# A change to a kernel

A Trainium2 kernel in raw Bass. Each change is traced through the code before it is run; then its result is given, and at the end why.

## The inputs

From the reference program:

~~~python
D_MODEL = 1024
BATCH = 1
SEQ = 512
DEPTH = 1
SSM_WIDTH = 512
SSM_GROUP = 16
SSM_GROUPS = SSM_WIDTH // SSM_GROUP
SSM_STATE = 64
DT_MIN = 0.001
DT_MAX = 0.1
N_HEADS = 8
N_KV_HEADS = 2
HEAD_DIM = 64
Q_PER_KV = N_HEADS // N_KV_HEADS
ATTN_WIDTH = N_HEADS * HEAD_DIM
KV_WIDTH = N_KV_HEADS * HEAD_DIM
WINDOW = 128
BLOCK = 128
SPLITS = (SSM_WIDTH,
          SSM_WIDTH + ATTN_WIDTH,
          SSM_WIDTH + ATTN_WIDTH + KV_WIDTH,
          SSM_WIDTH + ATTN_WIDTH + 2 * KV_WIDTH,
          SSM_WIDTH + ATTN_WIDTH + 2 * KV_WIDTH + D_MODEL)
IN_COLS = SSM_WIDTH + ATTN_WIDTH + 2 * KV_WIDTH + 2 * D_MODEL
N_GROUPS = 4
EXPERTS_PER_GROUP = 4
N_EXPERTS = N_GROUPS * EXPERTS_PER_GROUP
TOP_K = 2
D_EXPERT = 256
EPS = 1e-6
NEG = -1e30
kernel_name = "hybrid_s5_swa_sink_hmoe"
~~~

The reference program's inputs, by name, type and shape:

~~~text
x: float32 [1, 512, 1024]
norm_mix: float32 [1, 1024]
w_in: float32 [1, 1024, 3328]
ssm_lam_re: float32 [1, 32, 64]
ssm_lam_im: float32 [1, 32, 64]
ssm_log_dt: float32 [1, 32]
ssm_b_re: float32 [1, 32, 64, 16]
ssm_b_im: float32 [1, 32, 64, 16]
ssm_c_re: float32 [1, 32, 16, 64]
ssm_c_im: float32 [1, 32, 16, 64]
ssm_d: float32 [1, 512]
w_ssm_glu_val: float32 [1, 512, 1024]
w_ssm_glu_gate: float32 [1, 512, 1024]
q_norm: float32 [1, 64]
k_norm: float32 [1, 64]
attn_sinks: float32 [1, 8]
w_attn_up: float32 [1, 512, 1024]
w_out: float32 [1, 1024, 1024]
norm_ffn: float32 [1, 1024]
w_coarse: float32 [1, 1024, 4]
w_fine: float32 [1, 1024, 16]
w_expert_up: float32 [1, 16, 1024, 512]
w_expert_down: float32 [1, 16, 256, 1024]
~~~

## The kernel

This version passes the check below. Parts that the changes do not touch are left out, as marked.

~~~python
import math
from contextlib import ExitStack
import concourse.bass as bass
from concourse import mybir
F32 = mybir.dt.float32
F32R = mybir.dt.float32r
I32 = mybir.dt.int32
U32 = mybir.dt.uint32
ALU = mybir.AluOpType
ACT = mybir.ActivationFunctionType
AX_X = mybir.AxisListType.X
P = 128
EPS = 1e-6
MAGIC = 1.5 * 2.0 ** 23
TWO_PI_HIGH = 6.28125
TWO_PI_LOW = 2.0 * math.pi - TWO_PI_HIGH
HIDE = 1e30
GELU_IN = math.sqrt(2.0 / math.pi)
GELU_CUBE = 0.044715
def hybrid_layer(nc, x, norm_mix, w_in, lam_re, lam_im, log_dt, b_re, b_im, c_re, c_im, d_skip,
                 w_glu_val, w_glu_gate, q_norm, k_norm, sinks, w_attn_up, w_out, norm_ffn,
                 w_coarse, w_fine, w_up, w_down, out):
    SEQ, D = x.shape[1], x.shape[2]
    DC = D // P
    TT = SEQ // P
    SSM_W = d_skip.shape[1]
    CT_ = SSM_W // P
    GROUPS, STATE = lam_re.shape[1], lam_re.shape[2]
    GCH = b_re.shape[3]
    ST = GROUPS * STATE // P
    SPC = ST // CT_
    SUB = 4
    CH = SEQ // SUB
    TCH = 2 * GCH
    HEADS, HD = sinks.shape[1], q_norm.shape[1]
    KVH = 2
    QPK = HEADS // KVH
    AW = HEADS * HD
    KW = KVH * HD
    NG = w_coarse.shape[2]
    NE = w_fine.shape[2]
    EPG = NE // NG
    DE = w_down.shape[2]
    UP_N = 2 * DE
    CAP = P
    MORE = SEQ // CAP - 1
    LISTS = [0, 2, NE // 2, NE]
    NQ = TT * KVH
    assert CH == P and TCH * SUB == P and SPC * TCH == P and HD * 2 == P and UP_N == 512
    h2_rows = nc.dram_tensor("h2_rows", [SEQ, D], F32, kind="Internal").ap()
    out_rows = out[0]
    with ExitStack() as ctx:
        def sb(name, shape, dt=F32):
            return ctx.enter_context(nc.sbuf_tensor(name, shape, dt))
        def sem(name):
            return ctx.enter_context(nc.semaphore(name))
        SLOT = DC * 512
        DOWN = 2 * D
        SSM_FLOATS = 2 * 512 + 2 * 512 + 2 * SPC * (SUB + 1) * TCH + 512 + 2 * 512 + 2 * 512 + 2 * 512 + 6 * 512
        PIECE = DC * 256
# ... lines 61 to 70 left out
        def part(name, start, size, /, **dims):
            o = at[name] + start
            v = arenas[0][:, o:o + size] if name in front else arenas[1][:, o - n_front:o - n_front + size]
            if dims:
                v = v.rearrange("row (%s) -> row %s" % (" ".join(dims), " ".join(dims)),
                                **{k: d for k, d in list(dims.items())[1:]})
            return v
        def rounded(name, where, start, shape):
            return nc.alloc_sbuf_tensor_at(name, shape, F32R, offset=arena_at + 4 * (at[where] + start))
# ... lines 80 to 88 left out
        m_high = rounded("m_high", "gs", 0, [P, DC, SEQ])
        m_low = rounded("m_low", "ga", 0, [P, DC, SEQ])
        down = [part("ssm", s * DOWN, DOWN, k=2, n=D) for s in range(4)]
        up_high = [rounded(f"up_high{s}", "gs", s * SLOT, [P, SLOT]) for s in range(2)]
# ... lines 93 to 110 left out
        def R(i):
            return part("att", i * P, P)[0:ST, :]
# ... lines 113 to 118 left out
        def spart(name, start=0, size=None, /, **dims):
            return part("ssm", ssm[name][0] + start, size or ssm[name][1], **dims)
        Bre, Bim = (spart(n, s=ST, c=TCH) for n in ("Bre", "Bim"))
        Cre, Cim = (spart(n, s=ST, c=TCH) for n in ("Cre", "Cim"))
        NCL = SPC * (SUB + 1) * TCH
# ... lines 124 to 139 left out
        act_e = [part("ssm", 4 * DOWN + 1024 + 256 * i, 256) for i in range(2)]
        pick = [rounded(f"pick{i}", "rot", 512 * i, [P, TT, CAP])[:] for i in range(2)]
        ident = sb("ident", [P, P])
        before = sb("before", [P, P])
# ... lines 144 to 187 left out
        def bank(name):
            return ctx.enter_context(nc.psum_tensor(name, [P, 512], F32))
        pj = [bank("pj0"), bank("pj1")]
        tp = [bank("tp0"), bank("tp1")]
        sc = [bank("sc0"), bank("sc1")]
# ... lines 193 to 228 left out
        mg_full, mg_act, mg_free, merged_done = (sem(n) for n in ("mg_full", "mg_act", "mg_free", "merged_done"))
        x2_done = sem("x2_done")
        n2_done, h2_scaled, h2T_done, lg_full = (sem(n) for n in ("n2_done", "h2_scaled", "h2T_done", "lg_full"))
        h2_stored = [sem(f"h2_stored{t}") for t in range(TT)]
# ... lines 233 to 239 left out
        up_high_done, up_low_done = sem("up_high_done"), sem("up_low_done")
# ... lines 241 to 267 left out
        def uses(order, key):
            n = order.index(key)
            return n, n % 2, n // 2
# ... lines 271 to 275 left out
        NP = len(pieces)
        P_U, P_QKV, P_G, P_M, P_OUT = 0, 2, 5, 5 + DC, 5 + 2 * DC
        NOUT = NP - P_OUT
        SPLITS = {0: P_QKV + 2, TT + 1: P_G}
        on_pool = [n for n in range(NP) if n == 0 or P_G < n < P_M]
        on_dve = [n for n in range(NP) if n not in on_pool]
        def split_place(n):
            if P_QKV < n < P_G:
                return 4 + n - P_QKV - 1
            return n % 2 if n < P_OUT + 2 else 2 + n % 2
        ring = [part(name, o, SLOT) for name, o in (places[split_place(P_OUT + e)] for e in range(4))]
        up_low = [rounded(f"up_low{e}", *places[split_place(P_OUT + e)], [P, SLOT]) for e in range(4)]
        def piece_size(n):
            return 3 * 512 if pieces[n][0] == "merge" else PIECE
        def piece_used(eng, n):
            if n < P_QKV:
                eng.wait_ge(pj_full, pj_order.index(("u", 2 * n + 1)) + 1)
            elif n < P_G:
                eng.wait_ge(pj_full, pj_order.index(("qkv", TT - 1 if n == P_QKV else 2 * TT - 1)) + 1)
            elif n < P_M:
                eng.wait_ge(pj_full, pj_order.index(("gate", 2 * (n - P_G) + 1)) + 1)
            elif n < P_OUT:
                eng.wait_ge(mg_full, 3 * (n - P_M + 1))
            else:
                eng.wait_ge(pj_full, n_pj + NOUT * (TT - 1) + (n - P_OUT) // 2 * 2 + 2)
        def low_ready(eng, n):
            if n in on_pool:
                eng.wait_ge(low_done_p, on_pool.index(n) + 1)
            else:
                eng.wait_ge(low_done_v, on_dve.index(n) + 1)
        def piece_loads(n):
            return sum(16 * (3 if pieces[j][0] == "merge" else 1) for j in range(n % 2, n + 1, 2))
        def split_high(n):
            nc.scalar.wait_ge(raw_loaded[n % 2], piece_loads(n))
            if n >= P_OUT + 2:
                piece_used(nc.scalar, P_OUT - 1)
            elif P_QKV < n < P_G:
                nc.scalar.wait_ge(tp_full, tp_order.index(("ct", 1)) + 1)
            elif n >= 2:
                piece_used(nc.scalar, n - 4 if P_G <= n < P_G + 2 else n - 2)
            z = piece_size(n)
            nc.scalar.activation(w_high[split_place(n)][:, 0:z], raw[n % 2][:, 0:z], ACT.Copy).then_inc(high_done, 1)
        def split_low(eng, n):
            eng.wait_ge(high_done, n + 1)
            z = piece_size(n)
            s = split_place(n)
            eng.tensor_tensor(w_low[s][:, 0:z], raw[n % 2][:, 0:z], w_high[s][:, 0:z].bitcast(F32), ALU.subtract
                              ).then_inc(low_done_p if n in on_pool else low_done_v, 1)
        def half(h):
            return slice(h * SLOT // 2, (h + 1) * SLOT // 2)
        def piece_w(n, /, **dims):
            z = piece_size(n)
            pat = "p (%s) -> p %s" % (" ".join(dims), " ".join(dims))
            return [w[split_place(n)][:, 0:z].rearrange(pat, **dims) for w in (w_high, w_low)]
        def zy_parts(dst):
            early = slice(0, SEQ - P)
            return [(dst[:, 0:CT_ - 1, :], zT[:, 0:CT_ - 1, :]), (dst[:, CT_:, early], qT[:, :, early]),
                    (dst[:, CT_:, SEQ - P:], qT[:, :, SEQ - P:]), (dst[:, CT_ - 1, :], zT[:, CT_ - 1, :])]
        def merge_banks(m):
            return [pj[0], sc[0], mb[0]] if m % 2 == 0 else [pj[1], sc[1], mb[1]]
        def merge_tmp(m):
            return part("att", (m % 2) * 1536, 1536, f=3, t=SEQ)
        def bc(v, shape):
            return v.broadcast_to(shape)
# ... lines 340 to 421 left out
        def _(g):
            n_pool = [0]
            def link(ins):
                n_pool[0] += 1
                ins.then_inc(pool_chain, 1)
                g.wait_ge(pool_chain, n_pool[0])
# ... lines 428 to 434 left out
            def inverse_root(dst, src, width, ready, n, done):
                g.wait_ge(ready, n)
                g.tensor_tensor(dst, src, half_col[:, 0:width], ALU.pow).then_inc(done, 1)
# ... lines 438 to 443 left out
            g.iota(slot_no[:], pattern=[[1, CAP]], base=0, channel_multiplier=0,
                   allow_small_or_imprecise_dtypes=True).then_inc(const_ready, 1)
            g.iota(tok_id[:], pattern=[[P, TT]], base=0, channel_multiplier=1,
                   allow_small_or_imprecise_dtypes=True).then_inc(const_ready, 1)
            g.iota(e_no[:], pattern=[[1, NE]], base=0, channel_multiplier=0,
                   allow_small_or_imprecise_dtypes=True).then_inc(const_ready, 1)
            g.iota(e_rev[:], pattern=[[-1, NE]], base=NE, channel_multiplier=0,
                   allow_small_or_imprecise_dtypes=True).then_inc(const_ready, 1)
            link(g.iota(dist_raw, pattern=[[1, 2 * P]], base=-P, channel_multiplier=-1,
                        allow_small_or_imprecise_dtypes=True))
            link(g.affine_select(out=dist_raw, in_=dist_raw, compare_op=ALU.is_ge, fill=-HIDE, base=P,
                                 pattern=[[-1, 2 * P]], channel_multiplier=1))
# ... lines 456 to 489 left out
            for j in range(2 * TT):
                H = KVH if j < TT else HEADS
# ... lines 492 to 499 left out
            def gather(e):
                if e >= 2:
                    g.wait_ge(xt_full, 2 * (e - 1))
                g.indirect_dma_start(xg[e % 2], None, h2_rows,
                                     bass.IndirectOffsetOnAxis(idx_all[:, e:e + 1], 0)).then_inc(gathered[e % 2], 16)
            def add_rows(e):
                g.wait_ge(y_scaled, 2 * (e + 1))
                if e:
                    g.wait_ge(y_added, 16 * e)
                g.indirect_dma_start(out_rows, bass.IndirectOffsetOnAxis(idx_all[:, e:e + 1], 0), y_out[e % 2], None,
                                     compute_op=ALU.add).then_inc(y_added, 16)
            for t in range(TT):
                g.wait_ge(h2_stored[t], 16)
            for e in range(NE):
                if e == 5:
                    g.wait_ge(x2_stored, 16 * TT)
                if e >= 5:
                    add_rows(e - 5)
                if e in LISTS:
                    g.wait_ge(idx_done, LISTS.index(e) + 1)
                gather(e)
            for e in range(NE - 5, NE):
# ... lines 522 to 536 left out
        def _(act):
# ... lines 538 to 562 left out
            for c in range(CT_):
                n, b, _ = uses(pj_order, ("u", c))
                act.wait_ge(pj_full, n + 1)
                act.activation(uT[:, c].rearrange("p j n -> p n j"), pj[b][:].rearrange("p (n j) -> p n j", j=SUB),
                               ACT.Copy).then_inc(pj_free[b], 1)
                act.wait_ge(pj_free[b], uses(pj_order, ("u", c))[2] + 1)
# ... lines 569 to 572 left out
            for j in range(2 * TT):
                n, b, _ = uses(pj_order, ("qkv", j))
                W = KW if j < TT else AW
                act.wait_ge(pj_full, n + 1)
                if j >= 2:
                    act.wait_ge(qk_norm, j - 1)
                act.activation(qk_sq[j % 2][:, 0:W // HD, :], pj[b][:, 0:W], ACT.Square).then_inc(qk_evac, 1)
                if j < TT:
                    act.activation(v_tok[:, j, :], pj[b][:, KW:2 * KW], ACT.Copy).then_inc(v_done, 1)
                act.activation(qk_raw[j % 2][:, 0:W // HD, :], pj[b][:, 0:W], ACT.Copy).then_inc(pj_free[b], 1)
                if j in SPLITS:
                    split_high(SPLITS[j])
            for h in range(HEADS):
                act.activation(slope_eye[:, h, :], ident[:], ACT.Copy, scale=2.0 ** (-8.0 * (h + 1) / HEADS)).then_inc(slopes_done, 1)
            def high_zy(n, ready, count):
                act.wait_ge(ready, count)
                dst, src = zy_parts(h_high)[n]
                act.activation(dst, src, ACT.Copy).then_inc(zy_high, 1)
            for i in range(2 * DC + 1):
                if i < 2 * DC:
                    n, b, used = uses(pj_order, ("gate", i))
                    act.wait_ge(pj_full, n + 1)
                    dst = ts_gate[:, i, :] if i < DC else ta_gate[:, i - DC, :]
                    act.activation(dst, pj[b][:], ACT.Tanh, scale=0.5).then_inc(pj_free[b], 1)
                    if i % 2 == 0:
                        split_high(P_G + 1 + i // 2)
# ... lines 599 to 625 left out
                if i % 2 == 0 and i >= 2:
# ... lines 627 to 630 left out
                    act.activation(qT[:, 2 * kv:2 * kv + 2, blk * P:(blk + 1) * P],
                                   pj[b][:, 0:2 * P].rearrange("p (h q) -> p h q", h=2), ACT.Copy).then_inc(pj_free[b], 1)
                    act.wait_ge(pj_free[b], uses(pj_order, ("av", a))[2] + 1)
                    act.sem_inc(av_done, 1)
                    if a == NQ - 1:
                        high_zy(2, av_done, NQ)
                if i % 2 == 0 and i < 2 * DC:
                    a = i // 2
                    W = 2 * P if a >= KVH else P
# ... lines 640 to 647 left out
                if i % 2 == 0 and i < 2 * DC:
                    a = i // 2
                    W = 2 * P if a >= KVH else P
# ... lines 651 to 677 left out
            def merged_high(m):
                act.wait_ge(merged_done, m + 1)
                act.activation(m_high[:, m, :], merge_tmp(m)[:, 1, :], ACT.Copy).then_inc(m_high_done, 1)
# ... lines 681 to 691 left out
            for t in range(TT):
                act.wait_ge(x2_done, NOUT * (t + 1))
                act.activation(part("att", t % 2 * D, D), x2[:, t, :], ACT.Square, accum_out=ssq[:, TT + t:TT + t + 1]).then_inc(sq_done, 1)
                if t >= 2:
# ... lines 696 to 702 left out
            def high_up(e4, e, rnd, h):
                if h == 0:
                    act.wait_ge(ring_loaded[e4], rnd * 16 + 16)
                    if not (isinstance(e, int) and e < 2):
                        act.wait_ge(up_full, e - 1)
                act.activation(up_high[e4 % 2][:, half(h)], ring[e4][:, half(h)], ACT.Copy).then_inc(up_high_done, 1)
            def high_rows(e4, e):
                for f in range(2):
                    act.wait_ge(xt_full, e * 2 + (f + 1))
                    act.activation(xt_high[e4 % 2][:, 4 * f:4 * f + 4, :], tp[f][:].rearrange("p (k n) -> p k n", k=4),
                                   ACT.Copy).then_inc(xt_high_done, 1)
            def turned_act(e4, e):
                act.wait_ge(at_full, e + 1)
                act.activation(actT[e4 % 2], sc[1][:, 0:2 * P].rearrange("p (k n) -> p k n", k=2), ACT.Copy).then_inc(at_done, 1)
            def rows_out(e4, e):
                b = e4 % 2
                if not (isinstance(e, int) and e < 2):
                    act.wait_ge(y_added, e * 16 - 16)
                act.wait_ge(dn_full, e + 1)
                for h in range(2):
                    act.activation(y_out[b][:, h * 512:(h + 1) * 512], mb[h][:], ACT.Copy,
                                   scale=gate_all[:, bass.ds(e, 1)]).then_inc(y_scaled, 1)
            def step(r, e, rnd, before=True, two_before=True, last=False):
                n4, nrnd = (r + 1) % 4, (rnd if r < 3 else rnd + 1)
                if not last:
                    high_up(n4, e + 1, nrnd, 0)
                if two_before:
                    rows_out((r + 2) % 4, e - 2)
                if not last:
                    high_up(n4, e + 1, nrnd, 1)
                if before:
                    turned_act((r + 3) % 4, e - 1)
                act.wait_ge(up_full, e + 1)
                act.activation(th_e[r % 2], pj[r % 2][:, 0:DE], ACT.Tanh, scale=0.5).then_inc(th_done, 1)
                if not last:
                    high_rows(n4, e + 1)
# ... lines 739 to 757 left out
            with act.If(over > 0):
                act.wait_ge(y_added, 16 * NE)
                with act.Fori(0, MORE) as j:
                    with act.Fori(0, NE) as e:
                        act.wait_ge(o_up, j * NE + e + 1)
                        act.activation(th_e[0], pj[0][:, 0:DE], ACT.Tanh, scale=0.5).then_inc(o_th, 1)
                        act.wait_ge(o_at, j * NE + e + 1)
                        act.activation(actT[0], sc[1][:, 0:2 * P].rearrange("p (k n) -> p k n", k=2), ACT.Copy).then_inc(o_atd, 1)
# ... lines 766 to 771 left out
        def _(v):
            n_dve = [0]
            def mark(ins):
                n_dve[0] += 1
                ins.then_inc(dve_chain, 1)
            def settle():
                v.wait_ge(dve_chain, n_dve[0])
            def link(ins):
                mark(ins)
                settle()
            tt, ts, stt = v.tensor_tensor, v.tensor_scalar, v.scalar_tensor_tensor
            def scale_tile(t):
                v.wait_ge(rstd_done, t + 1)
                stt(xn[:, t, :], x_in[:, t, :], rstd[:, t:t + 1], mix_gain, ALU.mult, ALU.mult).then_inc(xn_done, 1)
            def norm2(t):
                if t == 0:
                    v.wait_ge(ffn_gain_loaded, 16)
                    for n in range(NP - 2, NP):
                        low_ready(v, n)
                if t >= 2:
                    v.wait_ge(h2_scaled, t - 1)
                    v.wait_ge(tp_full, n_tp + 2 * (t - 1))
                v.wait_ge(x2_done, NOUT * (t + 1))
                tt(xg[t % 2], x2[:, t, :], ffn_gain, ALU.mult).then_inc(n2_done, 1)
                v.wait_ge(sq_done, TT + t + 1)
                mean_var(ssq[:, TT + t:TT + t + 1], D)
            def norm2_turned(t):
                if t >= 2:
                    v.wait_ge(lg_full, t - 1)
                for f in range(2):
                    v.wait_ge(tp_full, n_tp + 2 * t + f + 1)
                    v.tensor_copy(xgT[t % 2][:, 4 * f:4 * f + 4, :], tp[f][:].rearrange("p (k n) -> p k n", k=4)
                                  ).then_inc(h2T_done, 1)
            def mean_var(dst, n):
                ts(dst, dst, 1.0 / n, EPS, ALU.mult, ALU.add).then_inc(var_done, 1)
# ... lines 807 to 819 left out
            def turned_low(n):
                t, f = n // 2, n % 2
                _, b, _ = uses(tp_order, ("h", t, f))
                v.wait_ge(h_high_done, n + 1)
                hs = (slice(None), slice(4 * f, 4 * f + 4), slice(t * P, (t + 1) * P))
                tt(h_low[hs], tp[b][:].rearrange("p (k n) -> p k n", k=4), h_high[hs].bitcast(F32), ALU.subtract
                   ).then_inc(tp_free[b], 1)
# ... lines 827 to 877 left out
            def cmul(dst, a, b_, tmp):
                mark(tt(tmp(0), a[0], b_[0], ALU.mult))
                mark(tt(tmp(1), a[1], b_[1], ALU.mult))
                mark(tt(tmp(2), a[0], b_[1], ALU.mult))
                mark(tt(tmp(3), a[1], b_[0], ALU.mult))
                settle()
                mark(tt(dst[0], tmp(0), tmp(1), ALU.subtract))
                mark(tt(dst[1], tmp(2), tmp(3), ALU.add))
                settle()
# ... lines 887 to 924 left out
            def qk_variance(j):
                H = KVH if j < TT else HEADS
                v.wait_ge(qk_evac, j + 1)
                link(v.tensor_reduce(qss[:, j, 0:H], qk_sq[j % 2][:, 0:H, :], AX_X, ALU.add))
                ts(qss[:, j, 0:H], qss[:, j, 0:H], 1.0 / HD, EPS, ALU.mult, ALU.add).then_inc(qk_var, 1)
# ... lines 930 to 942 left out
            def qk_turned(j):
                n, b, used = uses(tp_order, ("qkt", j))
                v.wait_ge(tp_full, n + 1)
                t = j % TT
                nh = KVH if j < TT else HEADS // 2
                src = tp[b][:, 0:nh * P].rearrange("p (h n) -> p h n", h=nh)
                if j < TT:
                    v.tensor_copy(kT[:, :, t * P:(t + 1) * P], src).then_inc(tp_free[b], 1)
                else:
                    ts(qT[:, :, t * P:(t + 1) * P], src, qg[:, 2:3], None, ALU.mult).then_inc(tp_free[b], 1)
                v.wait_ge(tp_free[b], used + 1)
                v.sem_inc(qT_done, 1)
            def input_weights(c):
                s0 = slice(c * SPC, (c + 1) * SPC)
                if c:
                    v.wait_ge(tp_full, uses(tp_order, ("w", c - 1, 1))[0] + 1)
                br, bi = Bre[:, s0], Bim[:, s0]
                mark(v.tensor_copy(w1[:, 0, :, SUB - 1, :], br))
                mark(v.tensor_copy(w1[:, 1, :, SUB - 1, :], bi))
                J = SUB - 1
                a, b_ = (bc(pw_down[:, f, :, s0].rearrange("p j (s o) -> p s j o", o=1), [P, SPC, J, TCH]) for f in range(2))
                cmul((w1[:, 0, :, 0:J, :], w1[:, 1, :, 0:J, :]), (steps(br, J), steps(bi, J)), (a, b_), lambda k: lt(k, J))
                v.sem_inc(w1_done, 1)
            def steps(w, n):
                return bc(w.rearrange("p s (o c) -> p s o c", o=1), [P, SPC, n, TCH])
            def lt(k, n):
                m = tb[k + 1] if k < 3 else weight_tmp
                return m.rearrange("p s (j c) -> p s j c", j=SUB)[:, :, 0:n, :]
# ... lines 971 to 989 left out
            def score_max(a):
                blk, kv = a // KVH, a % KVH
                W = 2 * P if blk else P
# ... lines 993 to 1002 left out
            def softmax_sum(a):
                st = lambda i: smx[:, a % 2, i, :]
                v.wait_ge(exp_done, (QPK + 1) * (a + 1))
                link(tt(st(4), st(4), st(3), ALU.add))
                v.reciprocal(st(5), st(4)).then_inc(sum_ready, 1)
            def scan_tile(c):
# ... lines 1009 to 1012 left out
                X, Y = (mb[i][:].rearrange("p (q n) -> p q n", q=SPC) for i in range(2))
# ... lines 1014 to 1027 left out
                L = slice(0, CH - 1)
# ... lines 1029 to 1042 left out
            def low_zy(n):
                v.wait_ge(zy_high, n + 1)
                dst, src = zy_parts(h_low)[n]
                tt(dst, src, zy_parts(h_high)[n][0].bitcast(F32), ALU.subtract).then_inc(zy_low, 1)
# ... lines 1047 to 1096 left out
            def merged_low(m):
                v.wait_ge(m_high_done, m + 1)
                mark(tt(m_low[:, m, :], merge_tmp(m)[:, 1, :], m_high[:, m, :].bitcast(F32), ALU.subtract))
                settle()
                v.sem_inc(m_low_done, 1)
            v.wait_ge(gates_done, 2 * DC)
            for m in range(DC):
                G, V, A = merge_banks(m)
# ... lines 1105 to 1118 left out
            for t in range(TT):
                if t:
                    norm2(t - 1)
                for p_ in range(NOUT):
                    n = NOUT * t + p_
                    if t == 0 and p_ + 1 < NOUT:
                        split_low(v, P_OUT + p_ + 1)
                    xs = x2[:, t, p_ * 256:(p_ + 1) * 256]
                    if t == 0:
                        v.wait_ge(pj_full, n_pj + n + 1)
                        got = pj[n % 2][:, 0:256]
                    else:
                        v.wait_ge(pj_full, n_pj + NOUT * t + p_ // 2 * 2 + 2)
                        got = pj[p_ // 2][:, (1 - p_ % 2) * 256:(2 - p_ % 2) * 256]
                    stt(xs, got, 0.5, xs, ALU.mult, ALU.add).then_inc(x2_done, 1)
                    if t and p_ == NOUT // 2 - 1:
                        norm2_turned(t - 1)
            norm2(TT - 1)
# ... lines 1137 to 1150 left out
            def first_max(dst, src, top, n):
                link(tt(r(11, n), src, bc(col(top), [P, TT, n]), ALU.is_equal))
                link(tt(r(11, n), r(11, n), rev(n), ALU.mult))
                link(v.tensor_reduce(s_(15), r(11, n), AX_X, ALU.max))
                link(tt(dst, r(11, n), bc(col(15), [P, TT, n]), ALU.is_equal))
# ... lines 1156 to 1199 left out
            def fill_lists(k):
                lo, hi = LISTS[k], LISTS[k + 1]
                for e in range(lo, hi):
                    if e >= 2:
                        v.wait_ge(idx_full, e - 1)
                    tt(pick[e % 2], bc(slot_no[:].rearrange("p (o n) -> p o n", o=1), [P, TT, CAP]),
                       bc(pos[:, e, :].rearrange("p (t o) -> p t o", o=1), [P, TT, CAP]), ALU.is_equal).then_inc(pick_done, 1)
                v.wait_ge(idx_full, hi)
                c0 = 128 + 64 * (k // 2)
                got = sc[k % 2][:, c0:c0 + 4 * (hi - lo)].rearrange("p (e n) -> p e n", n=4)
                v.tensor_copy(idx_all[:, lo:hi], got[:, :, 0])
                v.tensor_reduce(gate_all[:, lo:hi], got[:, :, 1:3], AX_X, ALU.add).then_inc(idx_done, 1)
# ... lines 1212 to 1216 left out
            def low_rows(e4, e):
                for f in range(2):
                    v.wait_ge(xt_high_done, e * 2 + (f + 1))
                    fs = (slice(None), slice(4 * f, 4 * f + 4), slice(None))
                    tt(xt_low[e4 % 2][fs], tp[f][:].rearrange("p (k n) -> p k n", k=4), xt_high[e4 % 2][fs].bitcast(F32),
                       ALU.subtract).then_inc(xt_done, 1)
            def low_up(e4, e, h):
                v.wait_ge(up_high_done, e * 2 + (h + 1))
                tt(up_low[e4][:, half(h)], ring[e4][:, half(h)], up_high[e4 % 2][:, half(h)].bitcast(F32), ALU.subtract
                   ).then_inc(up_low_done, 1)
            def swiglu(e4, e):
                b = e4 % 2
                v.wait_ge(th_done, e + 1)
                stt(a1_e[b], th_e[b], 1.0, pj[b][:, 0:DE], ALU.add, ALU.mult).then_inc(act_done, 1)
                v.wait_ge(act_done, e * 2 + 1)
                stt(act_e[b], a1_e[b], 0.5, pj[b][:, DE:UP_N], ALU.mult, ALU.mult).then_inc(act_done, 1)
            def step(r, e, last=False):
                n4 = (r + 1) % 4
                if not last:
                    low_up(n4, e + 1, 0)
                    low_up(n4, e + 1, 1)
                    low_rows(n4, e + 1)
                swiglu(r, e)
# ... lines 1240 to 1253 left out
            with v.If(over > 0):
                v.wait_ge(y_added, 16 * NE)
                with v.Fori(0, MORE) as j:
# ... lines 1257 to 1259 left out
                    with v.Fori(0, NE) as e:
                        tt(pick[0], bc(slot_no[:].rearrange("p (o n) -> p o n", o=1), [P, TT, CAP]),
                           bc(pos[:, bass.ds(e, 1), :].rearrange("p e (t o) -> p (e t) o", o=1), [P, TT, CAP]),
                           ALU.is_equal).then_inc(o_pick, 1)
# ... lines 1264 to 1270 left out
                        v.wait_ge(o_th, j * NE + e + 1)
                        stt(a1_e[0], th_e[0], 1.0, pj[0][:, 0:DE], ALU.add, ALU.mult).then_inc(o_act, 1)
                        v.wait_ge(o_act, (j * NE + e) * 2 + 1)
                        stt(act_e[0], a1_e[0], 0.5, pj[0][:, DE:UP_N], ALU.mult, ALU.mult).then_inc(o_act, 1)
                        v.wait_ge(o_st, (j * NE + e + 1) * 16)
        @block.tensor
        def _(pe):
            def fill(order, frees, key):
                n, b, used = uses(order, key)
                if used:
                    pe.wait_ge(frees[b], used)
                return b
            pe.wait_ge(const_ready, 3)
            for t in range(TT):
                pe.wait_ge(xn_done, t + 1)
                for f in range(2):
# ... lines 1287 to 1289 left out
                    ins.then_inc(tp_full, 1)
            def product(dst, terms, first=True, last=True):
                for i, ((sh, sl), (mh, ml)) in enumerate(terms):
                    pe.matmul(dst, sh, mh, start=first and i == 0, stop=False)
                    pe.matmul(dst, sh, ml, start=False, stop=False)
                    ins = pe.matmul(dst, sl, mh, start=False, stop=last and i == len(terms) - 1)
                return ins
            def piece_ready(n):
                pe.wait_ge(high_done, n + 1)
                low_ready(pe, n)
# ... lines 1300 to 1303 left out
            for c in range(CT_):
# ... lines 1305 to 1308 left out
                c0 = c % 2 * P
                product(pj[b][:], [(both(w, k, slice(c0, c0 + P)), both(h_hl, k, slice(None))) for k in range(DC)]
                        ).then_inc(pj_full, 1)
                if c == 0:
# ... lines 1313 to 1322 left out
                            ins = pe.transpose(tp[b][:, g * P:(g + 1) * P], c_exp[:, f, g].rearrange("p g s -> p (g s)"), ident[:])
                        ins.then_inc(tp_full, 1)
            def turn_qk(j):
                pe.wait_ge(qk_norm, j + 1)
                b = fill(tp_order, tp_free, ("qkt", j))
                for k in range(KVH if j < TT else HEADS // 2):
                    ins = pe.transpose(tp[b][:, k * P:(k + 1) * P],
                                       qk_nrm[j % 2][:, 2 * k:2 * k + 2, :].rearrange("p h d -> p (h d)"), ident[:])
                ins.then_inc(tp_full, 1)
            for j in range(2 * TT):
                b = fill(pj_order, pj_free, ("qkv", j))
                tok = slice(j % TT * P, (j % TT + 1) * P)
                if j < TT:
                    if j == 0:
                        piece_ready(P_QKV)
                    dst, w, at_k = pj[b][:, 0:256], piece_w(P_QKV, k=DC, n=256), lambda w, k: both(w, k, slice(None))
                else:
                    if j == TT:
                        piece_ready(P_QKV + 1)
                        piece_ready(P_QKV + 2)
                    dst = pj[b][:].rearrange("p (s n) -> p s n", s=2)
                    w = [q_split[:, :, f].rearrange("p s (k n) -> p s k n", k=DC) for f in range(2)]
                    at_k = lambda w, k: both(w, slice(None), k, slice(None))
                product(dst, [(both(h_hl, k, tok), at_k(w, k)) for k in range(DC)]).then_inc(pj_full, 1)
                if j >= 2:
                    turn_qk(j - 2)
            def scores(a):
                blk, kv = a // KVH, a % KVH
                W = 2 * P if blk else P
                t0 = blk * P
                pe.wait_ge(qT_done, 2 * TT)
                pe.wait_ge(const_ready, 10)
                pe.wait_ge(slopes_done, HEADS)
                if a:
                    pe.wait_ge(exp_done, (QPK + 1) * a)
                for h in range(QPK):
                    hh = kv * QPK + h
                    ps = slice((hh % 2) * HD, (hh % 2) * HD + HD)
                    dst = sc[h % 2][:, (h // 2) * 2 * P:(h // 2) * 2 * P + W]
                    pe.matmul(dst, slope_eye[:, hh, :], neg_dist[:, 2 * P - W:], start=True, stop=False)
                    ins = pe.matmul(dst, qT[ps, hh // 2, t0:t0 + P], kT[ps, kv, t0 + P - W:t0 + P], start=False, stop=True)
                ins.then_inc(sc_full, 1)
            def turn_probs(a):
                blk = a // KVH
                pe.wait_ge(p_done, QPK * (a + 1))
                for f in range(2 if blk else 1):
                    b = fill(tp_order, tp_free, ("pt", a, f))
                    for h in range(QPK):
                        ins = pe.transpose(tp[b][:, h * P:(h + 1) * P], probs[a % 2][:, h, f * P:(f + 1) * P], ident[:])
                    ins.then_inc(tp_full, 1)
            n_pt = [0]
            def values(a):
                blk, kv = a // KVH, a % KVH
                nf = 2 if blk else 1
                n_pt[0] += nf
                pe.wait_ge(pT_done, n_pt[0])
                pe.wait_ge(v_done, TT)
                b = fill(pj_order, pj_free, ("av", a))
                ph = pT.rearrange("p f (a b) q -> p f b a q", b=2)
                for odd in range(2):
                    for f in range(nf):
                        ins = pe.matmul(pj[b][odd * HD:(odd + 1) * HD, 0:2 * P].rearrange("p (a q) -> p a q", a=2),
                                        v_tok[:, blk - nf + 1 + f, kv * HD:(kv + 1) * HD], ph[:, f, odd],
                                        start=f == 0, stop=f == nf - 1)
                ins.then_inc(pj_full, 1)
            def turn_input_weights(c):
                pe.wait_ge(w1_done, c + 1)
                for f in range(2):
                    b = fill(tp_order, tp_free, ("w", c, f))
                    for q in range(SPC):
                        ins = pe.transpose(tp[b][:, q * P:(q + 1) * P], w1[:, f, q].rearrange("p i c -> p (i c)"), ident[:])
                    ins.then_inc(tp_full, 1)
            def own_inputs(c):
                pe.wait_ge(cl_done, c + 1)
                b = fill(tp_order, tp_free, ("k", c))
                for q in range(SPC):
                    s = c * SPC + q
                    dst = tp[b][0:TCH, q * P:(q + 1) * P]
                    pe.matmul(dst, Bre[:, s, :], CLre[:, q, 0:SUB, :], start=True, stop=False)
                    ins = pe.matmul(dst, Bim[:, s, :], CLim[:, q, 0:SUB, :], start=False, stop=True)
                ins.then_inc(tp_full, 1)
            def chunk_inputs(c):
                pe.wait_ge(w1T_done, 2 * (c + 1))
                pe.wait_ge(u4_loaded, 16 * SUB * SPC)
                if c:
                    pe.wait_ge(yv_done, c)
                    pe.wait_ge(y_evac, c)
                for q in range(SPC):
                    for f in range(2):
                        ins = pe.matmul(mb[f][:, q * P:(q + 1) * P], w1T[:, f, q, :], u4[:, c * SPC + q, :], start=True, stop=True)
                ins.then_inc(bu_full, 1)
            def chunk_outputs(c):
                pe.wait_ge(S_done, c + 1)
                pe.wait_ge(toep_done, SUB * (c + 1))
                yb = mb[0][:].rearrange("p (j c) -> p j c", j=SUB)
                for q in range(SPC):
                    dst = yb[:, :, q * TCH:(q + 1) * TCH]
                    pe.matmul(dst, u4[:, c * SPC + q, :], toep[:, q, :], start=q == 0, stop=False, skip_group_check=True)
                for q in range(SPC):
                    dst = yb[:, :, q * TCH:(q + 1) * TCH]
                    pe.matmul(dst, Sre[:, q, :], CLre[:, q, 1:, :], start=False, stop=False, skip_group_check=True)
                    ins = pe.matmul(dst, Sim[:, q, :], CLim[:, q, 1:, :], start=False, stop=q == SPC - 1, skip_group_check=True)
                ins.then_inc(y_full, 1)
            def turn_outputs(c):
                pe.wait_ge(y_evac, c + 1)
                yt = tb[0].rearrange("p q n -> p (q n)")
                for j in range(SUB):
                    ins = pe.transpose(mb[1][:, j * P:(j + 1) * P], yt[:, j * P:(j + 1) * P], ident[:])
                ins.then_inc(z_full, 1)
            for i in range(2 * DC + 1):
                if i < 2 * DC:
                    if i % 2 == 0:
                        piece_ready(P_G + i // 2)
                    w = piece_w(P_G + i // 2, k=DC, n=256)
                    b = fill(pj_order, pj_free, ("gate", i))
                    c0 = i % 2 * P
                    product(pj[b][:], [(both(w, k, slice(c0, c0 + P)), both(h_hl, k, slice(None))) for k in range(DC)]
                            ).then_inc(pj_full, 1)
                if i == 0:
                    for j in range(2 * TT - 2, 2 * TT):
                        turn_qk(j)
                if i % 4 == 0 and i >= 4:
                    turn_outputs(i // 4 - 1)
                if i % 4 == 0 and i < 2 * DC:
                    turn_input_weights(i // 4)
                if i % 4 == 1:
                    chunk_inputs(i // 4)
                if i % 4 == 2:
                    own_inputs(i // 4)
                if i % 2 == 0 and i < 2 * DC:
                    scores(i // 2)
                if i % 2 == 1:
                    if i % 4 == 3:
                        chunk_outputs(i // 4)
                    turn_probs(i // 2)
                if i % 2 == 0 and i >= 2:
                    values(i // 2 - 1)
            pe.wait_ge(gates_done, 2 * DC)
            pe.wait_ge(exp_done, (QPK + 1) * NQ)
            for m in range(DC):
                if m >= 2:
                    pe.wait_ge(mg_free, m - 1)
                piece_ready(P_M + m)
                w = piece_w(P_M + m, f=3, k=4, n=P)
                G, V, A = merge_banks(m)
                early = CT_ - 1 if m == 0 else 0
                if early:
                    pe.wait_ge(zy_low, 1)
                    for f, dst in ((0, G), (1, V)):
                        product(dst[:], [(both(w, f, k, slice(None)), both(h_hl, k, slice(None))) for k in range(early)], last=False)
                for f, dst, k0, done in ((2, A, CT_, 0), (0, G, 0, early), (1, V, 0, early)):
                    if m == 0:
                        pe.wait_ge(zy_low, 3 if f == 2 else 4)
                    product(dst[:], [(both(w, f, k, slice(None)), both(h_hl, k0 + k, slice(None))) for k in range(done, 4)],
                            first=not done).then_inc(mg_full, 1)
            m_hl = (m_high, m_low)
            def turn_norm2(t):
                pe.wait_ge(n2_done, t + 1)
                if t:
                    pe.wait_ge(h2T_done, 2 * t)
                else:
                    for b in range(2):
                        pe.wait_ge(tp_free[b], (n_tp + 1 - b) // 2)
                for f in range(2):
                    for k in range(4):
                        ins = pe.transpose(tp[f][:, k * P:(k + 1) * P], xg[t % 2][:, (4 * f + k) * P:(4 * f + k + 1) * P], ident[:])
                    ins.then_inc(tp_full, 1)
            def router(t):
                pe.wait_ge(h2T_done, 2 * (t + 1))
                for k in range(DC):
                    ins = pe.matmul(sc[0][:, t * (NG + NE):(t + 1) * (NG + NE)], xgT[t % 2][:, k, :], rw[:, k, :],
                                    start=k == 0, stop=k == DC - 1)
                ins.then_inc(lg_full, 1)
            for t in range(TT):
                for p_ in range(NOUT):
                    if t == 0:
                        piece_ready(P_OUT + p_)
                    w = piece_w(P_OUT + p_, k=DC, n=256)
                    n = NOUT * t + p_
                    tok = slice(t * P, (t + 1) * P)
                    if t == 0:
                        if n >= 2:
                            pe.wait_ge(x2_done, n - 1)
                        for k in range(DC):
                            if n == 0:
                                pe.wait_ge(m_low_done, k + 1)
                            ins = product(pj[n % 2][:, 0:256], [(both(m_hl, k, tok), both(w, k, slice(None)))],
                                          k == 0, k == DC - 1)
                        ins.then_inc(pj_full, 1)
                    elif p_ % 2 == 0:
                        pe.wait_ge(x2_done, n - 1 if n == NOUT else n - 2)
                        w2 = [x[:, p_ // 2].rearrange("p s (k n) -> p s k n", k=DC) for x in (out_high, out_low)]
                        product(pj[p_ // 2][:].rearrange("p (s n) -> p s n", s=2),
                                [(both(m_hl, k, tok), both(w2, slice(None), k, slice(None))) for k in range(DC)]).then_inc(pj_full, 2)
                    if t and p_ == NOUT // 2 - 1:
                        turn_norm2(t - 1)
                    if t and p_ == NOUT - 1:
                        router(t - 1)
            turn_norm2(TT - 1)
            router(TT - 1)
            pe.wait_ge(r_pe, 1)
            pe.wait_ge(const_ready, 10)
            flat = lambda i: rt[:, i].rearrange("p t e -> p (t e)")
            pe.matmul(sc[0][:, 0:TT * NE], before[:], flat(6), start=True, stop=False)
            pe.matmul(sc[0][:, 0:TT * NE], ones[:], flat(7), start=False, stop=True).then_inc(lg_full, 1)
            pe.matmul(mb[0][:, 0:NE], ones[:], cnt[:], start=True, stop=True).then_inc(lg_full, 1)
            pe.wait_ge(route_done, 1)
            def place_lists(lo, hi):
                for e in range(lo, hi):
                    place_list(e)
            def place_list(e):
                k = sum(e >= lo for lo in LISTS[1:])
                c0 = 128 + 64 * (k // 2) + 4 * (e - LISTS[k])
                pe.wait_ge(pick_done, e + 1)
                for t in range(TT):
                    ins = pe.matmul(sc[k % 2][:, c0:c0 + 4], pick[e % 2][:, t, :], tg[:, e, t, :], start=t == 0, stop=t == TT - 1)
                ins.then_inc(idx_full, 1)
            def turn_rows(e4, e, n_rows):
                pe.wait_ge(gathered[e4 % 2], n_rows)
                for f in range(2):
                    if not (isinstance(e, int) and e == 0):
                        pe.wait_ge(xt_done, e * 2 + (f - 1))
                    for k in range(4):
                        ins = pe.transpose(tp[f][:, k * P:(k + 1) * P], xg[e4 % 2][:, (4 * f + k) * P:(4 * f + k + 1) * P], ident[:])
                    ins.then_inc(xt_full, 1)
            def up(e4, e):
                pe.wait_ge(xt_done, (e + 1) * 2)
                if not (isinstance(e, int) and e < 2):
                    pe.wait_ge(act_done, e * 2 - 2)
                w = [x[:].rearrange("p (k n) -> p k n", k=DC) for x in (up_high[e4 % 2], up_low[e4])]
                for h in range(2):
                    pe.wait_ge(up_low_done, e * 2 + (h + 1))
                    for k in range(h * DC // 2, (h + 1) * DC // 2):
                        xs, ws = both((xt_high[e4 % 2], xt_low[e4 % 2]), k), both(w, k)
                        pe.matmul(pj[e4 % 2][:], xs[0], ws[0], start=k == 0, stop=False)
                        pe.matmul(pj[e4 % 2][:], xs[0], ws[1], start=False, stop=False)
                        ins = pe.matmul(pj[e4 % 2][:], xs[1], ws[0], start=False, stop=k == DC - 1)
                ins.then_inc(up_full, 1)
            def turn_act(n4, e):
                e4 = (n4 + 3) % 4
                pe.wait_ge(act_done, (e + 1) * 2)
                if not (isinstance(e, int) and e == 0):
                    pe.wait_ge(at_done, e)
                for k in range(2):
                    ins = pe.transpose(sc[1][:, k * P:(k + 1) * P], act_e[e4 % 2][:, k * P:(k + 1) * P], ident[:])
                ins.then_inc(at_full, 1)
            def down_(e4, e, rnd):
                pe.wait_ge(at_done, e + 1)
                pe.wait_ge(down_loaded[e4], rnd * 16 + 16)
                if not (isinstance(e, int) and e == 0):
                    pe.wait_ge(y_scaled, e * 2)
                for h in range(2):
                    for k in range(2):
                        ins = pe.matmul(mb[h][:], actT[e4 % 2][:, k, :], down[e4][:, k, h * 512:(h + 1) * 512], start=k == 0, stop=k == 1)
                ins.then_inc(dn_full, 1)
            def step(e4, e, rnd, first=False, lists=False, last=False):
                up(e4, e)
                if lists:
                    pe.wait_ge(idx_done, 2)
                    place_lists(LISTS[2], NE)
                if not first:
                    turn_act(e4, e - 1)
                if not last:
                    n4 = (e4 + 1) % 4
                    turn_rows(n4, e + 1, (rnd if e4 < 3 else rnd + 1) * 32 + (16 * (n4 // 2) + 16))
                if not first:
                    p4 = (e4 + 3) % 4
                    down_(p4, e - 1, rnd if e4 else rnd - 1)
            place_lists(0, LISTS[2])
            turn_rows(0, 0, 16)
            for e in range(4):
                step(e, e, 0, first=e == 0, lists=e == 3)
            with pe.Fori(0, NE // 4 - 2) as i:
                for r in range(4):
                    step(r, i * 4 + (r + 4), i + 1)
            for e in range(NE - 4, NE):
                step(e % 4, e, e // 4, last=e == NE - 1)
            turn_act(0, NE - 1)
            down_(3, NE - 1, NE // 4 - 1)
            pe.wait_ge(dn_full, NE)
            pe.sem_inc(o_dn, 1)
            pe.wait_ge(flag_done, 1)
            over = pe.value_load(flag[0:1, 0:1], min_val=0, max_val=1)
            with pe.If(over > 0):
                w = ring[0].rearrange("p (k n) -> p k n", k=DC)
                with pe.Fori(0, MORE) as j:
                    with pe.Fori(0, NE) as e:
                        b = j * NE + e
                        pe.wait_ge(o_pick, b + 1)
                        for t in range(TT):
                            ins = pe.matmul(sc[0][:, 128:132], pick[0][:, t, :],
                                            tg[:, bass.ds(e, 1), t, :].rearrange("p e n -> p (e n)"), start=t == 0, stop=t == TT - 1)
                        ins.then_inc(o_idxf, 1)
                        pe.wait_ge(o_gath, (b + 1) * 16)
                        for k in range(DC):
                            ins = pe.transpose(tp[k // 4][:, (k % 4) * P:(k % 4 + 1) * P], xg[0][:, k * P:(k + 1) * P], ident[:])
                        ins.then_inc(o_xt, 1)
                        pe.wait_ge(o_xtd, (b + 1) * 2)
                        pe.wait_ge(o_w, (b + 1) * 32)
                        for k in range(DC):
                            ins = pe.matmul(pj[0][:], xgT[0][:, k, :], w[:, k, :], start=k == 0, stop=k == DC - 1)
                        ins.then_inc(o_up, 1)
                        pe.wait_ge(o_act, (b + 1) * 2)
                        for k in range(2):
                            ins = pe.transpose(sc[1][:, k * P:(k + 1) * P], act_e[0][:, k * P:(k + 1) * P], ident[:])
                        ins.then_inc(o_at, 1)
                        pe.wait_ge(o_atd, b + 1)
                        for h in range(2):
                            for k in range(2):
                                ins = pe.matmul(mb[h][:], actT[0][:, k, :], down[0][:, k, h * 512:(h + 1) * 512], start=k == 0, stop=k == 1)
                        ins.then_inc(o_dn, 1)
_INS = ['x', 'norm_mix', 'w_in', 'ssm_lam_re', 'ssm_lam_im', 'ssm_log_dt', 'ssm_b_re', 'ssm_b_im', 'ssm_c_re',
        'ssm_c_im', 'ssm_d', 'w_ssm_glu_val', 'w_ssm_glu_gate', 'q_norm', 'k_norm', 'attn_sinks', 'w_attn_up',
        'w_out', 'norm_ffn', 'w_coarse', 'w_fine', 'w_expert_up', 'w_expert_down']
_OUTS = [((1, 512, 1024), 'float32')]
def kernel(**inputs):
    import numpy as _np
    import concourse.bacc as _bacc
    from concourse import mybir as _mybir
    from concourse.bass_utils import run_bass_kernel_spmd as _run
    nc = _bacc.Bacc("TRN2", target_bir_lowering=False, num_devices=1)
    arrays, args = {}, []
    for name in _INS:
        a = _np.ascontiguousarray(inputs[name])
        arrays[f"in_{name}_dram"] = a
        args.append(nc.dram_tensor(f"in_{name}_dram", a.shape, _mybir.dt.from_np(a.dtype), kind="ExternalInput").ap())
    for i, (shape, dtype) in enumerate(_OUTS):
        dt = _mybir.dt.from_np(_np.dtype(dtype))
        args.append(nc.dram_tensor(f"out_{i}_dram", shape, dt, kind="ExternalOutput").ap())
    hybrid_layer(nc, *args)
    r = _run(nc, [arrays], core_ids=[0])
    got = tuple(r.results[0][f"out_{i}_dram"] for i in range(len(_OUTS)))
    return got[0]
~~~

## The check

Each version is built for the chip and then run in the instruction-level simulator with its race detector on. The run must end, and the outputs must be finite and agree with the reference within bounds. A version can fail by a data race, a semaphore race, a deadlock, NaN or inf, wrong values, a read of memory that it has not written, or a refusal by the build. The simulator fills memory that was never written with NaN and refuses most reads of bytes that still belong to an earlier tile.

## Change 1, to the kernel above

~~~diff
--- before.py
+++ after.py
@@ -1520,16 +1520,24 @@
                         router(t - 1)
             turn_norm2(TT - 1)
             router(TT - 1)
+            def keep_busy(n):
+                for _ in range(n):
+                    pe.matmul(pj[1][:], m_low[:, 0, 0:P], m_low[:, 1, :], start=True, stop=True)
+            pe.wait_ge(x2_done, NOUT * TT)
+            keep_busy(14)
             pe.wait_ge(r_pe, 1)
             pe.wait_ge(const_ready, 10)
             flat = lambda i: rt[:, i].rearrange("p t e -> p (t e)")
             pe.matmul(sc[0][:, 0:TT * NE], before[:], flat(6), start=True, stop=False)
             pe.matmul(sc[0][:, 0:TT * NE], ones[:], flat(7), start=False, stop=True).then_inc(lg_full, 1)
             pe.matmul(mb[0][:, 0:NE], ones[:], cnt[:], start=True, stop=True).then_inc(lg_full, 1)
+            keep_busy(9)
             pe.wait_ge(route_done, 1)
             def place_lists(lo, hi):
                 for e in range(lo, hi):
                     place_list(e)
+                    if e < LISTS[2]:
+                        keep_busy(2)
             def place_list(e):
                 k = sum(e >= lo for lo in LISTS[1:])
                 c0 = 128 + 64 * (k // 2) + 4 * (e - LISTS[k])
@@ -1590,6 +1598,7 @@
                     down_(p4, e - 1, rnd if e4 else rnd - 1)
             place_lists(0, LISTS[2])
             turn_rows(0, 0, 16)
+            keep_busy(9)
             for e in range(4):
                 step(e, e, 0, first=e == 0, lists=e == 3)
             with pe.Fori(0, NE // 4 - 2) as i:
~~~

### Trace

1. The diff, hunk by hunk.
   - Hunk 1a adds `keep_busy(n)`: n matmuls into `pj[1][:]` ([128,512], one bank), stationary `m_low[:, 0, 0:P]`, moving `m_low[:, 1, :]`.
   - Hunk 1b adds a wait `x2_done >= NOUT * TT` and `keep_busy(14)` before `r_pe`.
   - Hunk 1c adds `keep_busy(9)` before `route_done`, and `keep_busy(2)` after each `place_list(e)` with e < `LISTS[2]`.
   - Hunk 2 adds `keep_busy(9)` between `turn_rows(0, 0, 16)` and the first `step`.
   - No increment is added.

2. Operand legality. `m_low` is `rounded("m_low", "ga", 0, [P, DC, SEQ])`, F32R with DC=8 and SEQ=512. The stationary operand is 128x128 and the moving one 128x512. The output is 512 fp32 = 2 KiB, one bank, and each matmul is a complete start/stop group. The projection already uses `m_low` as stationary, and F32R is the moving dtype there too. The operands are legal.

3. Were the bytes written? `merged_low(m)` writes `m_low[:, m, :]` for m = 0..7, and PE waited `m_low_done` up to 8 in the t == 0 projection. Chunks 0 and 1 are therefore initialised before the first `keep_busy`.

4. Does `pj[1]` still have a reader at hunk 1b? DVE's last reads are `got = pj[p_ // 2]...` for t=3. NOUT is 4 (four 256-wide pieces cover D=1024) and TT is 4, so the new wait is x2_done >= 16. The `stt` that reads `pj` increments `x2_done` itself, and the 16th increment comes from p_=3 of t=3. The wait is reachable: those DVE reads need only `pj_full`, already issued by PE. Bank closed, and no deadlock: DVE's `norm2_turned(2)` needs tp_full from `turn_norm2(2)`, which PE issues before this point.

5. Does anybody touch `pj[1]` between then and expert 1? The printed router uses `sc[0]`, `mb[0]` and later `sc[k % 2]`. Expert 0 uses `pj[0]`. ACT reads `pj[1]` in its step 1 only after `up_full` reaches 2, which follows PE's `up(1, 1)`, later in PE order than every `keep_busy`. That first matmul has `start=k == 0`, so the dummy's written bits are cleared. The Trainium skill's PSUM page says one engine's matmuls complete in program order. In the late call `place_lists(LISTS[2], NE)`, e runs 8..15, and `if e < LISTS[2]` with LISTS[2]=8 is false, so no dummy lands on live expert banks.

6. Who reuses the bytes of `m_low`? `up_high = [rounded(f"up_high{s}", "gs", s * SLOT, [P, SLOT]) ...]` with SLOT = 8*512 = 4096 floats. `up_high0` covers gs floats 0..4095, exactly `m_high`. `up_high1` covers gs+4096..gs+8191. The `gs` region holds `ts_gate`, DC*SEQ = 4096 floats, and `ga` the same for `ta_gate`. If `ga` follows `gs` at once, `up_high1` is `m_low` byte for byte. The region layout is in lines 61 to 70, left out; sizes and the two-slot use point to adjacency.

7. When is `up_high1` first written? In ACT's `step(0, 0, ...)`, n4=1: `high_up(1, 1, 0, 0)` waits `ring_loaded[1] >= 16`; e=1 is an int below 2, so no `up_full` wait. It writes floats 0..2047, which are chunks 0..3 of `m_low`. Both chunks that `keep_busy` reads lie inside. ACT's prologue is left out, but `high_rows(0, 0)` must precede step 0; it waits `xt_full` 1 and 2.

8. Hunks 1b and 1c against that write: `xt_full` reaches 2 only in `turn_rows(0, 0, 16)`, which PE issues after `place_lists(0, 8)` and its 16 dummies. If the ACT prologue holds `high_rows(0, 0)` before step 0, these dummies finish first in PE order. Those hunks close on that ordering.

9. Hunk 2: PE increments `xt_full` to 2 and then starts nine dummies of 512 columns. ACT, released by that same increment, does two copies in `high_rows(0, 0)` and goes straight into `high_up(1, 1, 0, 0)`. Does any wait place that after the dummies? Its only wait is `ring_loaded[1]`, a DMA count. The dummies increment nothing, and the next PE increment, `up_full` 1, is waited for only later in ACT's step. So the read of `m_low[:, 0:2]` and the write of `up_high1` half 0 are unordered.

10. In the earlier code the last `m_low` reader was the projection, ordered before ACT by `x2_done`; the new reader outlives that chain. Values would not suffer, since `pj[1]` is overwritten before use, but the race detector sees the access pair.

11. Forecast: a data race in SBUF between the `keep_busy(9)` after `turn_rows(0, 0, 16)` and ACT's `up_high[1]` write. The remaining doubt is the unseen adjacency of `gs` and `ga`; PSUM, counts and legality raise no fault.

Verdict before the run: it fails with a data race (chance of passing: 15 in 100).

### Result

The version failed with a data race.

~~~text
RaceCondition: Single-core race (core 0)
WRITE(up_high1_56) without proper synchronization with prior op READ(m_low_54) which is PE instruction #1734, but this WRITE is only synchronized with PE instructions through #1725.
Prior Instruction I-5164 :  PE Matmult out=[dt.float32@pj1_set:[[512, 128], [1, 512]]] in=[dt.float32r@m_low_54_set+512:[[4096, 128], [1, 512]], dt.float32r@m_low_54_set:[[4096, 128], [1, 128]]] start_tensor_calc=True stop_tensor_calc=True tile_size=(128, 128) tile_position=(0, 0) 
Current Instruction I-1574 : ACT Activation wait:S[ring_loaded1]>=16 out=[dt.float32r@up_high1_56_set:[[4096, 128], [1, 2048]]] in=[dt.float32@arena_front_set+4096:[[20480, 128], [1, 2048]], 0, 1, 0] func=ActivationFunctionType.Copy  update:S[up_high_done]++1
~~~

## Trying a fix

Step 9 found it. PE #1734 is the ninth dummy after `turn_rows(0, 0, 16)`, likely #1726 to #1734; #1725 is then that call's last transpose. The ACT write to `up_high1_56` waits only for `ring_loaded1`. The nine reads of `m_low_54` must precede the `xt_full` increments.

~~~diff
--- before.py
+++ after.py
@@ -1598,6 +1598,6 @@
                     down_(p4, e - 1, rnd if e4 else rnd - 1)
             place_lists(0, LISTS[2])
+            keep_busy(9)
             turn_rows(0, 0, 16)
-            keep_busy(9)
             for e in range(4):
                 step(e, e, 0, first=e == 0, lists=e == 3)
~~~

The nine dummies now precede the transpose through which the ACT write was already synchronized, so every `m_low` read is covered. They fill the wait for `gathered` instead of the waits of `up(0, 0)`, and all counts stay. `pj[1]` is still unread until expert 1. No wait is added, so no deadlock arises. A hidden second race over the arena is the small remaining risk. Chance of passing: 94 in 100.

The patched version passed the check.

The run confirms that the nine reads, issued before `turn_rows(0, 0, 16)`, no longer race; the patched version was not run on a chip. This cures the fault by order alone and adds no wait. It gives up the dummies between the transposes and `up(0, 0)`. "must precede" is too strong: a later PE increment that ACT awaits, or operands outside the reused bytes, could also serve. That the `xt_full` increments order the ACT write rests on the left-out ACT prologue, as in step 7: the printed lines do not show `high_rows(0, 0)` before step 0.

## Why change 1 failed

The rule comes from the message: an SBUF write must be synchronised with every earlier read of the same bytes by another engine, even a read whose product nobody uses. In the base kernel the last reader of `m_low` was the projection, and `x2_done` ordered it before the later writes.

On a chip the overlap could occur too, but by the code the products are never read, and `up(1, 1)` starts `pj[1]` afresh with `start=k == 0`. Only the checker objects; not run.

The trace in hindsight. The forecast was right, and step 9 decided it. Step 6 rested on left-out layout lines for `gs` and `ga`; the message confirms the overlap. Steps 7 to 9 rested on the left-out ACT prologue for `high_rows(0, 0)`; the message's synchronisation point, nine PE instructions before the read, fits that reading, and the pass of the patched version supports step 8's closing of the earlier dummies. Recounted: `x2_done` 4 * 4 = 16, eight lists with two dummies = 16, 2048 floats = four chunks of 512. Step 10's remark that values would not suffer holds by the code. Step 4's statement that the last DVE reads need only `pj_full` is false: in DVE's order they also stand behind the waits of `norm2(2)` and `norm2_turned(2)` on `h2_scaled`, `sq_done`, `tp_full` and `lg_full`. Step 4 itself then treats only `tp_full`. The new wait is still reachable, since the patched version, which keeps it, ran to its end. No second fault appeared.

To carry over. When warm-up matmuls that signal nothing are added after a PE increment, find every buffer placed over their operands, and check that its next writer waits, directly or through another engine, for an increment attached to a PE matmul, transpose or drain issued after them.
